# A change to a kernel

A Trainium2 kernel in raw Bass. Each change is traced through the code before it is run; then its result is given, and at the end why.

## The inputs

From the reference program:

~~~python
D_MODEL = 1024
BATCH = 1
SEQ = 1024
DEPTH = 1
DEC_BATCH = 8
DEC_SEQ = 8
PAST_LEN = 8192
PAGE_SIZE = 128
CONV_DIM = D_MODEL // 2
CONV_W = 3
GLA_HEADS = 4
GLA_DK = D_MODEL // 2
GLA_DV = D_MODEL
GLA_HEAD_K = GLA_DK // GLA_HEADS
GLA_HEAD_V = GLA_DV // GLA_HEADS
GLA_GATE_RANK = 16
GLA_GATE_TAU = 16.0
GLA_CHUNK = 16
PEER_HEADS = 8
PEER_NKEYS = 128
PEER_EXPERTS = PEER_NKEYS * PEER_NKEYS
PEER_QDIM = 256
PEER_HALF = PEER_QDIM // 2
PEER_TOPK = 16
PEER_BLOCK = 128
N_MOD = 6
EPS = 1e-6
IN_SIZES = (CONV_DIM, CONV_DIM, CONV_DIM, GLA_DK, GLA_DK, GLA_DV, GLA_DV, D_MODEL, D_MODEL, GLA_GATE_RANK)
W_IN_COLS = sum(IN_SIZES)
kernel_name = "hybrid_conv_gla_peer_decoder_step"
_drawn_inputs = setup_inputs
def setup_inputs(seed: int = 0) -> dict:
    key = jax.random.key(seed)
    ks = jax.random.split(key, 26)
    def nrm(k, shape, scale):
        return jax.random.normal(k, shape, jnp.float32) * scale
    def gain(k, width):
        return 1.0 + nrm(k, (DEPTH, width), 0.05)
    return {
        'x_prompt': nrm(ks[0], (BATCH, SEQ, D_MODEL), 1.0),
        'x_sample': nrm(ks[1], (DEC_BATCH, DEC_SEQ, D_MODEL), 1.0),
        'c_prompt': nrm(ks[2], (BATCH, D_MODEL), 1.0),
        'c_sample': nrm(ks[3], (DEC_BATCH, D_MODEL), 1.0),
        'state_conv': nrm(ks[4], (DEPTH, DEC_BATCH, CONV_W - 1, CONV_DIM), 1.0),
        'state_gla': nrm(ks[5], (DEPTH, DEC_BATCH, GLA_HEADS, GLA_HEAD_K, GLA_HEAD_V), 1.0),
        'norm_mix_pre': gain(ks[6], D_MODEL),
        'norm_mix_post': gain(ks[7], D_MODEL),
        'norm_ffn_pre': gain(ks[8], D_MODEL),
        'norm_ffn_post': gain(ks[9], D_MODEL),
        'w_ada': nrm(ks[10], (DEPTH, D_MODEL, N_MOD * D_MODEL), 0.5 * D_MODEL ** -0.5),
        'b_ada': nrm(ks[11], (DEPTH, N_MOD * D_MODEL), 0.02),
        'w_in': nrm(ks[12], (DEPTH, D_MODEL, W_IN_COLS), D_MODEL ** -0.5),
        'conv_w': nrm(ks[13], (DEPTH, CONV_W, CONV_DIM), CONV_W ** -0.5),
        'conv_b': nrm(ks[14], (DEPTH, CONV_DIM), 0.02),
        'w_alpha': nrm(ks[15], (DEPTH, GLA_GATE_RANK, GLA_DK), GLA_GATE_RANK ** -0.5),
        'b_alpha': nrm(ks[16], (DEPTH, GLA_DK), 0.1),
        'gla_norm_w': gain(ks[17], GLA_DV),
        'w_proj_a': nrm(ks[18], (DEPTH, CONV_DIM, D_MODEL), CONV_DIM ** -0.5),
        'w_proj_b': nrm(ks[19], (DEPTH, GLA_DV, D_MODEL), GLA_DV ** -0.5),
        'w_out': nrm(ks[20], (DEPTH, D_MODEL, D_MODEL), D_MODEL ** -0.5),
        'peer_wq': nrm(ks[21], (DEPTH, D_MODEL, PEER_HEADS * PEER_QDIM), D_MODEL ** -0.5),
        'peer_subkeys': nrm(ks[22], (DEPTH, PEER_HEADS, 2, PEER_NKEYS, PEER_HALF), PEER_HALF ** -0.5),
        'peer_u': nrm(ks[23], (DEPTH, PEER_EXPERTS, D_MODEL), D_MODEL ** -0.5),
        'peer_v': nrm(ks[24], (DEPTH, PEER_EXPERTS, D_MODEL), PEER_HEADS ** -0.5),
    }
def setup_inputs(seed=0):
    import zlib
    import numpy as np
    out = dict(_drawn_inputs(seed))
    spreads = {}
    factors = {'norm_ffn_post': 3.907, 'conv_b': 2.772}
    for name, (base, spread) in spreads.items():
        noise = np.random.default_rng([zlib.crc32(name.encode()), seed]).standard_normal(out[name].shape)
        drawn = base * np.exp(spread * noise) if base else spread * noise
        out[name] = __import__('jax').numpy.asarray(drawn.astype(out[name].dtype))
    for name, factor in factors.items():
        out[name] = (out[name] * factor).astype(out[name].dtype)
    return out
~~~

## The kernel

This version passes the check below. Parts that the changes do not touch are left out, as marked.

~~~python
import numpy as np
import concourse.bass as bass
from concourse import mybir
from concourse.alu_op_type import AluOpType as ALU
from contextlib import ExitStack
F32 = mybir.dt.float32
F32R = mybir.dt.float32r
BF16 = mybir.dt.bfloat16
U32 = mybir.dt.uint32
ACT = mybir.ActivationFunctionType
AX = mybir.AxisListType
P = 128
D = 1024
KD = D // P
SEQ = 1024
NSEQ, LSEQ = 8, 8
T = SEQ + NSEQ * LSEQ
NC = 1 + NSEQ
NT = -(-T // P)
TAIL = T - (NT - 1) * P
NST = NT - 1 + NSEQ
TB = [(0, 384), (384, 384), (768, 320)]
CC = D // 2 // P
CW = 3
H, DK, DV = 4, 128, 256
RANK = 16
TAU = 16.0
LV = 7
PH, NK, TOPK = 8, 128, 16
HK = PH * TOPK
STRIPS = ((0, 0, 1, 16), (16, 1, 4, 8), (40, 4, 16, 4))
PAIRED = 88
GR = 32
EPS = 1e-6
LOWEST = -3.0e38
# ... lines 36 to 42 stand in the diff
GATE1, GAIN2, SHIFT2, GATE2 = range(NROW)
class Steps:
    def __init__(self, eng, sem, base=0):
        self.eng, self.sem, self.base, self.n = eng, sem, base, 0
    def __call__(self, ins, passed=None):
        self.n += 1
        ins.then_inc(self.sem, 1)
        self.eng.wait_ge(self.sem, self.base + self.n)
        if passed is not None:
            self.eng.sem_inc(passed, 1)
def rows(t):
    return P if t < NT - 1 else TAIL
def col(t):
    return t * P if t < 2 else EARLY if t == NT - 1 else LATE + (t - 2) * P
def per_sequence(ap):
    return ap[:, :, None].broadcast_to([P, NSEQ, LSEQ])
def chunk_masks():
    sums = np.zeros((2, LV + 2, P, P), np.float32)
    pairs = np.zeros((2, LV + 1, P, P), np.float32)
    j, i = np.arange(P)[:, None], np.arange(P)[None, :]
    for kind, (n, size) in enumerate([(P, P), (TAIL, LSEQ)]):
        ok = (j < n) & (i < n)
        for l in range(LV):
            half = 1 << l
            if 2 * half > size:
                continue
            mid = i // (2 * half) * (2 * half) + half
            sums[kind, l] = ok & (((i >= mid) & (j >= mid) & (j <= i)) | ((i < mid) & (j > i) & (j < mid)))
            pairs[kind, l] = ok & (i // (2 * half) == j // (2 * half)) & (i >= mid) & (j < mid)
        start = i // size * size
        sums[kind, LV] = ok & (j >= start) & (j <= i)
        sums[kind, LV + 1] = ok & (j > i) & (j < start + size)
        pairs[kind, LV] = ok & (i == j)
    return sums.transpose(2, 0, 1, 3).copy(), pairs.transpose(2, 0, 1, 3).copy()
class Scope:
    def __init__(self, nc, name):
        self.nc, self.name, self.tensors, self.engines, self.sems = nc, name, ExitStack(), ExitStack(), []
    def __enter__(self):
        return self
    def __exit__(self, *a):
        self.engines.close()
        if self.sems:
            self.nc.clear_and_free_semaphores(self.sems)
            self.nc.all_engine_barrier()
        self.tensors.close()
    def sb(self, name, shape, dt=F32):
        return self.tensors.enter_context(self.nc.sbuf_tensor(f"{self.name}_{name}", shape, dt))
    def ps(self, name, shape):
        return self.tensors.enter_context(self.nc.psum_tensor(f"{self.name}_{name}", shape, F32))
    def sem(self, name):
        self.sems.append(self.nc.alloc_semaphore(f"{self.name}_{name}"))
        return self.sems[-1]
    def block(self):
        return self.engines.enter_context(self.nc.Block())
def project3(nc, banks, w_hi, w_lo, rhs_hi, rhs_lo, nk):
    for bank, (t0, n) in zip(banks, TB):
        for k in range(nk):
            hi, lo = rhs_hi[:, k, t0:t0 + n], rhs_lo[:, k, t0:t0 + n]
            nc.tensor.matmul(bank[:, 0:n], w_hi[:, k, :], hi, start=(k == 0), stop=False)
            nc.tensor.matmul(bank[:, 0:n], w_hi[:, k, :], lo, start=False, stop=False)
            last = nc.tensor.matmul(bank[:, 0:n], w_lo[:, k, :], hi, start=False, stop=(k == nk - 1))
        yield last
def split(nc, pool, hi, lo, raw, high, low, count):
    nc.gpsimd.tensor_copy(hi, raw).then_inc(high, 1)
    pool.wait_ge(high, count)
    nc.gpsimd.tensor_tensor(lo, raw, hi.bitcast(F32), ALU.subtract).then_inc(low, 1)
def norm_squares(nc, act, s, src, sq, ready=None, chunks=range(KD)):
    for k in chunks:
        if ready is not None:
            act.wait_ge(ready, k + 1)
        if k >= 2:
            act.wait_ge(s["summed"], k - 1)
        nc.scalar.activation(sq[:, k % 2, :], src[:, k, :], ACT.Square).then_inc(s["squared"], 1)
def norm_sums(nc, pe, s, ones, sq, banks, chunks=range(KD)):
    for k in chunks:
        pe.wait_ge(s["squared"], k + 1)
        for bank, (t0, n) in zip(banks, TB):
            last = nc.tensor.matmul(bank[:, 0:n], ones[:, :], sq[:, k % 2, t0:t0 + n],
                                    start=(k == 0), stop=(k == KD - 1))
        last.then_inc(s["summed"], 1)
# ... lines 123 to 130 left out
def modulate(nc, step, out, src, rstd, tmp, gain, shift, done, chunks=range(KD)):
    for k in chunks:
# ... lines 133 to 135 left out
        for a, b in ((0, EARLY), (LATE, T)):
# ... lines 137 to 142 left out
def condition_phase(nc, A, G):
    with Scope(nc, "cond") as sc:
# ... lines 145 to 148 left out
        x = sc.sb("x", [P, KD, T])
# ... lines 150 to 156 left out
        sq = sc.sb("sq", [P, 2, T])
        root = sc.sb("root", [P, T])
        tmp = sc.sb("tmp", [P, T])
# ... lines 160 to 299 left out
def heads_phase(nc, A, G):
    with Scope(nc, "gla") as sc:
# ... lines 302 to 311 left out
        q, k = sc.sb("q", [P, T]), sc.sb("k", [P, T])
# ... lines 313 to 316 left out
        r = sc.sb("r", [P, 2, T])
        o = sc.sb("o", [P, 2, T])
# ... lines 319 to 335 left out
        sg = v[:].rearrange("p t e -> p (t e)")[:, 0:2 * T].rearrange("p (e t) -> p e t", e=2)
        flat = soft[:].rearrange("p t d -> p (t d)")[:, 0:T]
# ... lines 338 to 549 left out
        def _(act):
# ... lines 551 to 556 left out
            with act.Fori(0, H) as i:
# ... lines 558 to 561 left out
                steps = Steps(act, M["act_own"], 4 * i)
# ... lines 563 to 567 left out
                for part in (soft[:, 0:NT - 1, :], soft[0:TAIL, NT - 1, :]):
                    steps(nc.scalar.activation(part, part, ACT.Exp, scale=-1.0))
                for n, part in ((P, soft[:, 0:NT - 1, :]), (TAIL, soft[0:TAIL, NT - 1, :])):
                    steps(nc.scalar.activation(part, part, ACT.Ln, bias=G["one"][0:n, 0:1]))
# ... lines 572 to 717 left out
BT = 4
FRONT = 4
class Part:
    def __init__(self, index, first, last):
# ... lines 722 to 725 left out
        self.samples = NT - 1 in ORDER[first:last]
        self.prompt = self.n - TAIL * self.samples
        self.first = col(ORDER[first])
        self.scored = [i for i, u in enumerate(self.tiles) if u in SCORED]
        self.dotted = [i for i, u in enumerate(self.tiles) if u not in SCORED]
PARTS = [Part(i, a, b) for i, (a, b) in enumerate(BLOCKS)]
class Stream:
    def __init__(self, sc, sources, by_vector, raws=4, pairs=4):
        self.sources, self.by_vector, self.raws, self.pairs = sources, by_vector, raws, pairs
        self.raw = sc.sb("w", [P, raws, KD, P])
        self.hi, self.lo = sc.sb("w_hi", [P, pairs, KD, P], F32R), sc.sb("w_lo", [P, pairs, KD, P], F32R)
        self.landed = [sc.sem(f"w_in{b}") for b in range(raws)]
        self.high, self.low, self.used = sc.sem("w_high"), sc.sem("w_low"), sc.sem("w_used")
    def bring(self, sp, i):
        if i < len(self.sources):
            if i >= self.raws:
                sp.wait_ge(self.low, i - self.raws + 1)
            src = self.sources[i]
            sp.dma_start(self.raw[:, i % self.raws, 0:src.shape[1]], src).then_inc(self.landed[i % self.raws], 16)
    def make_high(self, nc, act, i):
        if i < len(self.sources):
            nk = self.sources[i].shape[1]
            act.wait_ge(self.landed[i % self.raws], 16 * (i // self.raws) + 16)
            if i >= self.pairs:
                act.wait_ge(self.used, i - self.pairs + 1)
            nc.scalar.activation(self.hi[:, i % self.pairs, 0:nk], self.raw[:, i % self.raws, 0:nk], ACT.Copy).then_inc(self.high, 1)
    def make_low(self, nc, pool, i):
        if i < len(self.sources) and i not in self.by_vector:
            nk = self.sources[i].shape[1]
            pool.wait_ge(self.high, i + 1)
            nc.gpsimd.tensor_tensor(self.lo[:, i % self.pairs, 0:nk], self.raw[:, i % self.raws, 0:nk],
                                    self.hi[:, i % self.pairs, 0:nk].bitcast(F32), ALU.subtract).then_inc(self.low, 1)
    def make_low_on_vector(self, nc, dve, i):
        if i < len(self.sources) and i in self.by_vector:
            nk = self.sources[i].shape[1]
            if i - 1 not in self.by_vector:
                dve.wait_ge(self.low, i)
            dve.wait_ge(self.high, i + 1)
            nc.vector.tensor_tensor(self.lo[:, i % self.pairs, 0:nk], self.raw[:, i % self.raws, 0:nk],
                                    self.hi[:, i % self.pairs, 0:nk].bitcast(F32), ALU.subtract).then_inc(self.low, 1)
    def start(self, nc, sp=None, act=None, pool=None):
        for i in range(self.pairs):
            if sp is not None:
                self.bring(sp, i)
            if act is not None:
                self.make_high(nc, act, i)
            if pool is not None:
                self.make_low(nc, pool, i)
    def product(self, nc, pe, i, out, x, between):
        nk = self.sources[i].shape[1]
        w_hi, w_lo = self.hi[:, i % self.pairs], self.lo[:, i % self.pairs]
        pe.wait_ge(self.low, i + 1)
        for k in range(nk):
            pe.wait_ge(x.low, x.lows(k))
            nc.tensor.matmul(out, w_hi[:, k, :], x.hi[:, k, :], start=(k == 0), stop=False)
            nc.tensor.matmul(out, w_hi[:, k, :], x.lo[:, k, :], start=False, stop=False)
            last = nc.tensor.matmul(out, w_lo[:, k, :], x.hi[:, k, :], start=False, stop=(k == nk - 1))
            if k == nk - 1:
                last.then_inc(self.used, 1)
            between(k + 1, nk)
class Halves:
    def __init__(self, sc, tag, chunks, n, source, group, slots=2):
        self.groups, self.group, self.slots, self.source = chunks // group, group, slots, source
        self.raw = sc.sb(f"{tag}_raw", [P, slots, group, n])
        self.hi, self.lo = sc.sb(f"{tag}_hi", [P, chunks, n], F32R), sc.sb(f"{tag}_lo", [P, chunks, n], F32R)
        self.landed = [sc.sem(f"{tag}_in{b}") for b in range(slots)]
        self.high, self.low = sc.sem(f"{tag}_high"), sc.sem(f"{tag}_low")
    def lows(self, k):
        return k // self.group + 1
    def fetch(self, sp, g):
        if g >= self.slots:
            sp.wait_ge(self.low, g - self.slots + 1)
        sp.dma_start(self.raw[:, g % self.slots], self.source(g)).then_inc(self.landed[g % self.slots], 16)
    def make_high(self, nc, act, g):
        here = slice(g * self.group, (g + 1) * self.group)
        act.wait_ge(self.landed[g % self.slots], 16 * (g // self.slots + 1))
        nc.scalar.activation(self.hi[:, here, :], self.raw[:, g % self.slots], ACT.Copy).then_inc(self.high, 1)
    def make_low(self, nc, dve, g):
        here = slice(g * self.group, (g + 1) * self.group)
        dve.wait_ge(self.high, g + 1)
        nc.vector.tensor_tensor(self.lo[:, here, :], self.raw[:, g % self.slots], self.hi[:, here, :].bitcast(F32),
                                ALU.subtract).then_inc(self.low, 1)
class Gather:
    NUV, NZ, ND, NH, NS, AHEAD, AHEAD_V = 9, 3, 4, 6, 8, 4, 12
    NIDX = 6
    def __init__(self, nc, A, G, sc):
        self.nc, self.A, self.G, self.PS = nc, A, G, G["PS"]
        self.uv = sc.sb("uv", [P, 2 * self.NUV, D])
        self.idx, self.gate = sc.sb("idx", [P, self.NIDX, P], U32), sc.sb("gate", [P, self.NIDX, P])
        self.spot = sc.sb("spot", [P, self.NIDX, P], U32)
        self.zw = sc.sb("zw", [P, self.NZ * BT, 2 * GR - 1])
        self.halves, self.pre = sc.sb("halves", [P, self.ND, 2, BT]), sc.sb("pre", [P, self.ND, BT])
        self.score = sc.sb("score", [P, self.NS, BT])
        self.ge = sc.sb("ge", [P, self.ND, BT])
        self.hT = sc.sb("hT", [3 * GR, self.NH, D], BF16)
        self.sel, self.sel_in = sc.sb("sel", [3 * GR, GR], BF16), sc.sb("sel_in", [3 * GR, GR])
        self.y = sc.sb("y", [P, D])
        names = "sel_in ready idx_set h_spread dotted summed gelled weighed v_mm y_out y_saved".split()
        self.M = {n: sc.sem(n) for n in names}
        self.uv_in = [sc.sem(f"uv_in{b}") for b in range(2 * self.NUV)]
        self.s_in = [sc.sem(f"s_in{b}") for b in range(self.NS)]
        self.h_in = [sc.sem(f"h_in{b}") for b in range(self.NH)]
        self.tokens = []
        self.groups = []
        for u in range(NT):
            g = rows(ORDER[u]) // GR
            self.groups += [(u, j) for j in range(g) if u not in SCORED]
            self.tokens += [(u, c, j) for c in range(GR) for j in range(g)]
        self.scored = [u in SCORED for u, c, j in self.tokens]
        self.before = [next(n for n, k in enumerate(self.tokens) if k[0] == u) for u in range(NT)] + [T]
        self.last_of = {g: max(n for n, k in enumerate(self.tokens) if (k[0], k[2]) == g) for g in self.groups}
        self.h_at = [max([self.before[u] - 24, 0] + ([self.last_of[self.groups[g - self.NH]] + 1] if g >= self.NH else []))
                     for g, (u, j) in enumerate(self.groups)]
        assert all(self.h_at[g] <= self.before[u] + j for g, (u, j) in enumerate(self.groups))
        assert self.h_at == sorted(self.h_at)
        self.rank = [0]
        self.place, self.landed, self.freed = [], [], []
        uses = [0] * (2 * self.NUV)
        owner = {}
        at = 0
        for n, alone in enumerate(self.scored):
            wide = 1 if alone else 2
            slot = at % (2 * self.NUV)
            assert slot + wide <= 2 * self.NUV
            self.rank.append(self.rank[-1] + (not alone))
            uses[slot] += 1
            self.place.append(slot)
            self.landed.append(16 * uses[slot])
            had = [owner[slot + i] for i in range(wide) if slot + i in owner]
            self.freed.append(max(had) // BT + 1 if had else 0)
            for i in range(wide):
                owner[slot + i] = n
            at += wide
        self.scored_before = [sum(self.scored[0:BT * q:BT]) for q in range(T // BT + 1)]
        self.part_of = {u: part.index for part in PARTS for u in part.tiles}
        self.at = {e: 0 for e in ("pool", "pe", "act", "dve", "sp")}
        self.loaded, self.limit = 0, T
        self.ready_tiles = set()
    def steps(self, engine, upto, end=T):
        upto = min(upto, end)
        first = self.at[engine]
        self.at[engine] = max(first, upto)
        return range(first, upto)
    def fetch(self, pool, upto):
        far = self.AHEAD_V if upto < T and self.scored[upto] else self.AHEAD
        for n in self.steps("pool", min(upto + far, self.limit) if upto else 0):
            u, c, j = self.tokens[n]
            q, e = divmod(n, BT)
            if n == self.before[u]:
                pool.wait_ge(self.M["idx_set"], u + 1)
            if self.freed[n]:
                pool.wait_ge(self.M["v_mm"], self.freed[n])
            at, slot = j * GR + c, self.place[n]
            index = lambda of: bass.IndirectOffsetOnAxis(ap=of[:, u % self.NIDX, at:at + 1], axis=0)
            if not self.scored[n]:
                self.nc.gpsimd.indirect_dma_start(out=self.uv[:, slot:slot + 2, :].rearrange("p s d -> p (s d)"), out_offset=None,
                                                  in_=self.A["uv"], in_offset=index(self.idx)).then_inc(self.uv_in[slot], 16)
                continue
            s = self.scored_before[q]
            if e == 0 and s >= self.NS:
                pool.wait_ge(self.M["gelled"], q - self.NS + 1)
            self.nc.gpsimd.indirect_dma_start(out=self.uv[:, slot, :], out_offset=None,
                                              in_=self.A["uv"].rearrange("e (s d) -> (e s) d", s=2), in_offset=index(self.idx)
                                              ).then_inc(self.uv_in[slot], 16)
            self.nc.gpsimd.indirect_dma_start(out=self.score[:, s % self.NS, e:e + 1], out_offset=None,
                                              in_=self.A[f"scores{self.part_of[u]}"].rearrange("d p (s o) -> (d p s) o", o=1), in_offset=index(self.spot)
                                              ).then_inc(self.s_in[s % self.NS], 16)
    def spread(self, pe, upto):
        nc, M, PS = self.nc, self.M, self.PS
        for s in self.steps("pe", 2 * upto if isinstance(upto, int) else int(2 * upto), 2 * T):
            n, f = divmod(s, 2)
            u, c, j = self.tokens[n]
            if s == 0:
                pe.wait_ge(M["ready"], 2)
            if not self.scored[n]:
                g = self.groups.index((u, j))
                if c == 0 and f == 0:
                    pe.wait_ge(self.h_in[g % self.NH], 48 * (g // self.NH) + 48)
                if self.rank[n]:
                    pe.wait_ge(M["dotted"], 2 * self.rank[n] + f - 1)
                nc.tensor.matmul(PS[:, f, :], self.sel[:, c:c + 1].broadcast_to([3 * GR, P]), self.hT[:, g % self.NH, f * 512:(f + 1) * 512],
                                 start=True, stop=True).then_inc(M["h_spread"], 1)
            if n >= BT and f == 1 and n % BT in (1, 2):
                self.summed(pe, n // BT - 1, n % BT - 1)
        if self.at["pe"] == 2 * T and upto >= T:
            for e in range(2):
                self.summed(pe, T // BT - 1, e)
    def summed(self, pe, q, e):
        nc, M, PS = self.nc, self.M, self.PS
        u = self.tokens[BT * q][0]
        if e == 0:
            pe.wait_ge(M["weighed"], q + 1)
            if BT * q == self.before[u]:
                pe.wait_ge(M["y_out"], u)
        for n in range(BT * q, BT * q + BT):
            u, c, j = self.tokens[n]
            z = n % (self.NZ * BT)
            if self.scored[n] and e == 0:
                pe.wait_ge(self.uv_in[self.place[n]], self.landed[n])
            v = self.place[n] + (not self.scored[n])
            last = nc.tensor.matmul(PS[j * GR:(j + 1) * GR, 2 + e, :], self.zw[:, z, GR - 1 - c:2 * GR - 1 - c],
                                    self.uv[:, v, e * 512:(e + 1) * 512],
                                    start=(c == 0), stop=(c == GR - 1), skip_group_check=True)
        if e:
            last.then_inc(M["v_mm"], 1)
    def gelu(self, act, upto):
        nc, M = self.nc, self.M
        for n in self.steps("act", upto):
            u = self.tokens[n][0]
            if n % BT == BT - 1:
                q = n // BT
                s = self.scored_before[q]
                if self.scored[n]:
                    act.wait_ge(self.s_in[s % self.NS], 16 * BT * (s // self.NS + 1))
                    pre = self.score[:, s % self.NS, :]
                else:
                    act.wait_ge(M["summed"], q - s + 1)
                    pre = self.pre[:, q % self.ND, :]
                if q >= self.ND:
                    act.wait_ge(M["weighed"], q - self.ND + 1)
                nc.scalar.activation(self.ge[:, q % self.ND, :], pre, ACT.Gelu_apprx_tanh).then_inc(M["gelled"], 1)
            if u and n == self.before[u] + 2:
                self.emptied(act, u - 1)
        if self.at["act"] == T and upto >= T:
            self.emptied(act, NT - 1)
    def emptied(self, act, u):
        m = rows(ORDER[u])
        act.wait_ge(self.M["v_mm"], self.before[u + 1] // BT)
        if u:
            act.wait_ge(self.M["y_saved"], 16 * u)
        self.nc.scalar.activation(self.y[0:m, :], self.PS[0:m, 2:4, :].rearrange("p b d -> p (b d)"), ACT.Copy).then_inc(self.M["y_out"], 1)
    def dots(self, dve, upto):
        nc, M, PS = self.nc, self.M, self.PS
        for n in self.steps("dve", upto):
            q, e = n // BT, n % BT
            s, d = self.place[n], (n // BT) % self.ND
            if self.scored[n]:
# ... lines 963 to 966 left out
            if e == 0 and q >= self.ND:
                dve.wait_ge(M["gelled"], q - self.ND + 1)
# ... lines 969 to 975 left out
            if e == BT - 1:
# ... lines 977 to 979 left out
        if self.at["dve"] == T and upto >= T:
            self.weigh(dve, T // BT - 1)
    def weigh(self, dve, q):
        u, c, j = self.tokens[BT * q]
        dve.wait_ge(self.M["gelled"], q + 1)
        if q >= self.NZ:
            dve.wait_ge(self.M["v_mm"], q - self.NZ + 1)
        cs = BT // (rows(ORDER[u]) // GR)
        gate = self.gate[:, u % self.NIDX, 0:rows(ORDER[u])].rearrange("p (j c) -> p c j", c=GR)[:, c:c + cs, :]
        z = BT * (q % self.NZ)
        self.nc.vector.tensor_tensor(self.zw[:, z:z + BT, GR - 1].rearrange("p (c j) -> p c j", c=cs),
                                     self.ge[:, q % self.ND, :].rearrange("p (c j) -> p c j", c=cs), gate,
                                     ALU.mult).then_inc(self.M["weighed"], 1)
    def turn(self, sp, upto):
        nc, M, A = self.nc, self.M, self.A
        for n in self.steps("sp", upto):
            u = self.tokens[n][0]
            while self.loaded < len(self.groups) and self.h_at[self.loaded] <= n:
# ... lines 998 to 1000 left out
                if g >= self.NH:
                    sp.wait_ge(M["h_spread"], 2 * self.rank[self.last_of[self.groups[g - self.NH]]] + 2)
                for piece in range(3):
                    sp.dma_start(self.hT[piece * GR:(piece + 1) * GR, g % self.NH, :],
                                 A["pieces"][t, piece, j * GR:(j + 1) * GR, :]).then_inc(self.h_in[g % self.NH], 16)
# ... lines 1006 to 1010 left out
class Turns:
    def __init__(self, lo, hi, steps):
        self.lo, self.hi, self.steps = lo, hi, steps
    def before(self):
        return self.upto(-1)
    def upto(self, j):
        return self.lo + (self.hi - self.lo) * (j + 2) // (self.steps + 1)
# ... lines 1018 to 1579 left out
def pick_phase(nc, A, G, part, gat, w, w0, h_hi, h_lo, best, place, lo, hi):
    with Scope(nc, f"pick{part.index}") as sc:
# ... lines 1582 to 1599 left out
        scored, nd = part.scored, len(part.scored)
# ... lines 1601 to 1612 left out
        upto = lambda j: turns.upto(j - early) if j >= early else lo
        @block.sync
        def _(sp):
            def keep(c):
                for i, t in enumerate(scored):
# ... lines 1618 to 1640 left out
        def _(pe):
            def chunk(j):
# ... lines 1643 to 1645 left out
                for i, t in enumerate(scored):
# ... lines 1647 to 1702 left out
        def _(dve):
# ... lines 1704 to 1770 left out
            for j in range(NJ):
# ... lines 1772 to 1779 left out
                if q == 1 and i:
                    t, here = i - 1, (u0 + i - 1) % gat.NIDX
                    dve.wait_ge(r_out, 2 * i)
                    if t not in scored:
# ... lines 1784 to 1786 left out
                    done = scored.index(t)
# ... lines 1788 to 1799 left out
def last_phase(nc, A, G, gat):
    with Scope(nc, "fin") as sc:
# ... lines 1802 to 1810 left out
        assert at == sorted(at) and all(b - a >= 12 for a, b in zip(at, at[1:])) and at[-1] < T - 16
# ... lines 1812 to 1817 left out
        def _(sp):
# ... lines 1819 to 1822 left out
                if u >= 2:
                    sp.wait_ge(saved[u % 2], 16 * (u // 2))
                if u < NT - 1:
                    sp.wait_ge(gat.M["y_saved"], 16 * u + 16)
                    sp.dma_start(y[0:R[u], u % 2, :], A["y"][u, 0:R[u], :]).then_inc(y_in[u % 2], 16)
                sp.dma_start(x2[0:R[u], u % 2, :], A["x2"][u, 0:R[u], :]).then_inc(x2_in[u % 2], 16)
            def keep(u):
                sp.wait_ge(done, u + 1)
                sp.dma_start(A["out_y"][u, 0:R[u], :], mine(u)).then_inc(saved[u % 2], 16)
            for u in range(NT - 1):
                gat.turn(sp, at[u] - 8)
                bring(u)
                gat.turn(sp, at[u] + 3)
                keep(u)
            bring(NT - 1)
            gat.turn(sp, T)
            keep(NT - 1)
            for b in range(2):
                sp.wait_ge(saved[b], 16 * ((NT + 1 - b) // 2))
        @block.gpsimd
        def _(pool):
            gat.fetch(pool, T)
        @block.tensor
        def _(pe):
            gat.spread(pe, T)
        @block.scalar
        def _(act):
            def roots(u):
                m, b = R[u], u % 2
                act.wait_ge(squared, u + 1)
                nc.scalar.activation(root[0:m, b:b + 1], ss[0:m, b:b + 1], ACT.Ln, bias=G["eps"][0:m, 0:1],
                                     scale=1.0 / D).then_inc(logged, 1)
                act.wait_ge(logged, u + 1)
                nc.scalar.activation(root[0:m, b:b + 1], root[0:m, b:b + 1], ACT.Exp, scale=-0.5).then_inc(rooted, 1)
            for u in range(NT - 1):
                gat.gelu(act, at[u])
                roots(u)
            gat.gelu(act, T)
            roots(NT - 1)
        @block.vector
        def _(dve):
            def squares(u):
                m, b = R[u], u % 2
                if u < NT - 1:
                    dve.wait_ge(y_in[b], 16 * (u // 2) + 16)
                else:
                    dve.wait_ge(gat.M["y_out"], NT)
                if u >= 2:
                    dve.wait_ge(rooted, u - 1)
                if u:
                    dve.wait_ge(squared, u)
                nc.vector.tensor_tensor_reduce(junk[0:m, :], mine(u), mine(u), 1.0, 0.0, ALU.mult, ALU.add,
                                               ss[0:m, b:b + 1]).then_inc(squared, 1)
            def finish(u):
                m, b = R[u], u % 2
                dve.wait_ge(rooted, u + 1)
                dve.wait_ge(gain_in, 16 + 16 * NSEQ)
                nc.vector.scalar_tensor_tensor(out=mine(u), in0=mine(u), scalar=root[0:m, b:b + 1],
                                               in1=(gain_s if u == sample else gain)[0:m, :], op0=ALU.mult, op1=ALU.mult).then_inc(scaled, 1)
                dve.wait_ge(scaled, u + 1)
                dve.wait_ge(x2_in[b], 16 * (u // 2) + 16)
                nc.vector.tensor_tensor(mine(u), mine(u), x2[0:m, b, :], ALU.add).then_inc(done, 1)
            for u in range(NT - 1):
                gat.dots(dve, at[u])
                squares(u)
                gat.dots(dve, at[u] + 2)
                finish(u)
            gat.dots(dve, T)
            squares(NT - 1)
            finish(NT - 1)
def prepare_phase(nc, A, gat):
    with Scope(nc, "ready") as sc:
        block = sc.block()
        @block.sync
        def _(sp):
            sp.dma_start(gat.sel_in[:], A["sel"]).then_inc(gat.M["sel_in"], 16)
        @block.gpsimd
        def _(pool):
            nc.gpsimd.memset(gat.zw[:], 0.0).then_inc(gat.M["ready"], 1)
        @block.scalar
# ... lines 1903 to 1909 stand in the diff
        for name, shape in (("ones", [P, P]), ("ident", [P, P]), ("iota", [P, NK]), ("eps", [P, 1]), ("one", [P, 1]),
                            ("carry", [P, CC, CW - 1])):
            G[name] = top.sb(name, shape)
        G["m_mm"], G["cleared"] = top.sem("m_mm"), top.sem("cleared")
        with Scope(nc, "stream") as route:
            G["h_hi"], G["h_lo"] = route.sb("h_hi", [P, KD, T], F32R), route.sb("h_lo", [P, KD, T], F32R)
            condition_phase(nc, A, G)
            heads_phase(nc, A, G)
        with Scope(nc, "peer") as peer:
            gat = Gather(nc, A, G, peer)
            prepare_phase(nc, A, gat)
            with Scope(nc, "flow") as flow:
                once = ([A["w_conv"][c, q] for c in range(CC) for q in range(3)] + [A["w_gate_ab"][d, q] for d in range(KD) for q in range(2)] +
                        [A[name][d] for d in range(KD) for name in ("w_proj_a", "w_proj_b")] +
                        [A["w_out"][d] for d in range(KD)] + [A["w_query"][i] for i in range(2 * PH)])
                table = [A["u_chunks"][c, k] for c in range(NCHUNK) for k in range(NKP)]
                sources, by_vector = [], set()
                for part in PARTS:
                    part.w0 = len(sources)
                    sources += once + (table if part.scored else [])
                    if part.index and PARTS[part.index - 1].scored:
                        by_vector |= set(range(part.w0 + 4, len(sources) + 4))
                w = Stream(flow, sources, by_vector)
                lo, done = 0, 0
                for part in PARTS:
                    w0 = part.w0
                    shares = SHARES[part.index]
                    end = gat.before[part.tiles[part.scored[0]]] if part.scored else shares[-1]
                    marks = [lo + (end - lo) * sum(shares[:i]) // sum(shares) for i in range(len(shares) + 1)]
                    part.m_before = done
                    gat.limit = min([gat.before[part.tiles[i]] for i in part.scored], default=T)
                    done += 4 * len(part.tiles)
                    with Scope(nc, f"join{part.index}") as join:
                        a_in = join.sb("a_in", [P, CC, part.n])
                        mix_phase(nc, A, G, part, gat, w, w0, a_in, marks[0], marks[1])
                        merge_phase(nc, A, G, part, gat, w, w0 + 28, a_in, marks[1], marks[2])
                    with Scope(nc, f"mid{part.index}") as mid:
                        m_rows = mid.sb("m", [P, len(part.tiles), D])
                        out_phase(nc, A, G, part, gat, w, w0 + 44, m_rows, marks[2], marks[3])
                        norm_phase(nc, A, G, part, gat, m_rows, marks[3], marks[4])
                    gat.ready_tiles |= set(part.tiles)
                    with Scope(nc, f"lists{part.index}") as lists:
                        shape = [P, len(part.tiles), 2 * PH, TOPK]
                        best, place = lists.sb("best", shape), lists.sb("place", shape, U32)
                        h_hi, h_lo = (lists.sb(q, [P, KD, part.n], F32R) for q in ("h_hi", "h_lo"))
                        keys_phase(nc, A, G, part, gat, w, w0 + 52, h_hi, h_lo, best, place, marks[4], marks[5])
                        pick_phase(nc, A, G, part, gat, w, w0 + 68, h_hi, h_lo, best, place, marks[5], marks[6])
                    lo, gat.limit = marks[6], T
            last_phase(nc, A, G, gat)
def chunked(a):
    a = np.asarray(a)
    a = a.reshape(a.shape[:-1] + (-1, P))
    return np.ascontiguousarray(np.moveaxis(a, -1, 0))
def blocks_of(w):
    k, n = w.shape
    return np.ascontiguousarray(w.reshape(k // P, P, n // P, P).transpose(2, 1, 0, 3))
def arrange(i):
    i = {k: np.asarray(v) for k, v in i.items()}
    sizes = (D // 2, D // 2, D // 2, H * DK, H * DK, H * DV, H * DV, D, D, RANK)
    cuts = np.cumsum((0,) + sizes)
    part = [i["w_in"][0][:, a:b] for a, b in zip(cuts[:-1], cuts[1:])]
    bg, cg, hin, q, k, v, r, ga, gb = (blocks_of(p) for p in part[:9])
    x = np.concatenate([i["x_prompt"].reshape(SEQ, D), i["x_sample"].reshape(NSEQ * LSEQ, D)]).T
    sums, pairs = chunk_masks()
    seq_rows = (np.arange(TAIL)[:, None] // LSEQ == np.arange(NSEQ)[None, :]).astype(np.float32)
    sel = (np.arange(3 * GR)[:, None] % GR == np.arange(GR)[None, :]).astype(np.float32)
    a = {
        "x": np.concatenate([x[:, t * P:t * P + rows(t)] for t in ORDER], 1).reshape(KD, P, T),
        "cond": chunked(np.concatenate([i["c_prompt"], i["c_sample"]])).transpose(0, 2, 1),
        "ada_bias": chunked(i["b_ada"][0]),
        "gains": chunked(np.concatenate([i["norm_mix_pre"], i["norm_mix_post"], i["norm_ffn_pre"], i["norm_ffn_post"]])),
        "w_ada": i["w_ada"][0].reshape(KD, P, 12, 512).transpose(2, 1, 0, 3),
        "w_low": part[9].reshape(KD, P, RANK).transpose(1, 0, 2),
        "w_alpha": np.concatenate([i["w_alpha"][0], i["b_alpha"]]),
        "gla_norm": chunked(i["gla_norm_w"][0]),
        "seq_rows": seq_rows, "mask_sums": sums, "mask_pairs": pairs,
        "w_heads": np.stack([q, k, v[0::2], v[1::2], r[0::2], r[1::2]], 1),
        "state": i["state_gla"][0].transpose(1, 2, 0, 3),
        "conv_w": chunked(i["conv_w"][0]), "conv_b": chunked(i["conv_b"][0]),
        "conv_state": chunked(i["state_conv"][0]).transpose(0, 3, 1, 2),
# ... lines 1990 to 1996 left out
        "u_chunks": i["peer_u"][0].T.reshape(NKP, KPAIR, P, NCHUNK, CHUNK).transpose(3, 0, 2, 1, 4).reshape(NCHUNK, NKP, P, KD, P),
        "x_rows": np.stack([np.pad(x.T[t * P:(t + 1) * P], ((0, P - rows(t)), (0, 0))) for t in ORDER]),
# ... lines 1999 to 2003 left out
_SCRATCH = {"ob": (NB, P, H, 2, MOST), "h1": (NB, P, KD, MOST), "rows": (NROW, NC, D), "sig": (NB, KD, P, 2, MOST),
            "merged": (NB, P, KD, MOST), "x2": (NT, P, D), "h2": (NT, P, KD, P), "pieces": (NT, 3, P, D), "y": (NT, P, D),
            **{f"scores{part.index}": (len(part.scored), P, NK * NK) for part in PARTS if part.scored}}
def kernel(**inputs):
# ... lines 2008 to 2023 left out
    y = y[:T]
# ... lines 2025 to 2029 left out
~~~

## The check

Each version is built for the chip and then run in the instruction-level simulator with its race detector on. The run must end, and the outputs must be finite and agree with the reference within bounds. A version can fail by a data race, a semaphore race, a deadlock, NaN or inf, wrong values, a read of memory that it has not written, or a refusal by the build. The simulator fills memory that was never written with NaN and refuses most reads of bytes that still belong to an earlier tile.

## Change 1, to the kernel above

~~~diff
--- before.py
+++ after.py
@@ -36,7 +36,7 @@
 ORDER = (0, 1, NT - 1) + tuple(range(2, NT - 1))
 EARLY = 2 * P
 LATE = EARLY + NSEQ * LSEQ
-SCORED = frozenset((3, 4, 5, 7, 8))
+SCORED = frozenset((6, 7, 8))
 CHUNK, KPAIR = 512, 2
 NCHUNK, NKP = NK * NK // CHUNK, KD // KPAIR
 NROW = 4
@@ -1903,7 +1903,7 @@
         def _(act):
             act.wait_ge(gat.M["sel_in"], 16)
             nc.scalar.activation(gat.sel[:], gat.sel_in[:], ACT.Copy).then_inc(gat.M["ready"], 1)
-SHARES = {0: (0, 0, 0, 0, 0, 24), 1: (45, 25, 20, 20, 40, 148), 2: (95, 52, 36, 45, 62, 222)}
+SHARES = {0: (0, 0, 0, 0, 0, 24), 1: (94, 50, 38, 42, 90, 100), 2: (86, 42, 38, 38, 60, 120)}
 def hybrid_decoder(nc, A):
     with Scope(nc, "all") as top:
         G = {"PS": top.ps("PS", [P, 8, 512])}
~~~

### Trace

1. Hunk one: `SCORED` goes from {3,4,5,7,8} to {6,7,8}. It feeds `groups`, `scored`, `place`, `landed`, `freed`, `scored_before`, `_SCRATCH`, `part.scored`, `sources`, `by_vector` and `gat.limit`. Hunk two: `SHARES[1]` and `SHARES[2]` change, which moves the marks where each phase hands the gather on.

2. Sizes: T=1088, NT=9, TAIL=64, and position 2 is the tail. `before` = 0,128,256,320,448,576,704,832,960,1088. `BLOCKS` is left out. The old shares of part 2 sum to 512 = 832-320, which fits parts of positions 0-2, 3-5 and 6-8.

3. Do six `hT` slots serve 22 groups? Group 6 takes group 0's slot: `h_at`=125, limit 130. Groups 16 and 17 give 445 and 446 against 450 and 451. Groups 20 and 21 give 573 and 574 against 578 and 579. The list 296, 424, 445, 446, 552, 573, 574 is sorted. Both asserts hold.

4. Does a wide token straddle the ring of 18? Tokens 0..703 start on even slots, and the last even slot is 16. Token 704 has `at`=1408, slot 4, width 1. The placement assert holds. The scored quads are one contiguous run, so quad `s-NS` is really `q-NS`, which matches the `gelled` wait.

5. Tables: part 1 has none now, so `scores1` is absent, and its tokens take the `uv` branch. `scores2` has three planes, as `scores1` had; its largest flat index is below 3*128*16384 = 6291456. `by_vector` becomes empty because `PARTS[1].scored` is empty, so Pool makes every low and increments `low` in one order. `make_low` and `make_low_on_vector` test the same set, so no low is missing or doubled.

6. Index slots: positions 6, 7, 8 reuse slots 0, 1, 2 of `NIDX`=6. Part 2's picking starts at `marks[5]`, computed below as 515, past token 320. Old rows are consumed by then.

7. Marks of part 1: `part.scored` is empty, so `end = shares[-1]` = 100, `lo`=24, and the sum is 414. `24 + 76*S//414` for S=94,144,182,224,314,414 gives 41, 50, 57, 65, 81, 100. Part 2: `lo`=100, `end`=704, sum 384, giving 235, 301, 361, 420, 515, 704. These are slower or faster paces, but they are also phase ends.

8. Can a phase end at each mark? `fetch(upto)` issues unscored tokens through `upto+3`. Token n reuses the slots of n-9, so it waits for `v_mm >= (n-9)//4+1`. `spread(upto)` handles tokens through `upto-1`, and quad q increments `v_mm` only at token 4q+6 (`n % BT` equal to 2).

9. Mark 41: token 44 reuses 35, quad 8, `v_mm`>=9. PE passes token 38, so 9 arrives. Mark 50: token 53 reuses 44, quad 11, so Pool waits for `v_mm` 12. PE through token 49 has made its last increment at token 46, quad 10, value 11. Quad 11 is summed at token 50, which belongs to the next phase.

10. Can the next phase begin? `Turns.upto(steps-1)` is exactly `hi`, so merge ends at 50. The phase's `Scope` exit runs `all_engine_barrier()` after its semaphores are cleared. Pool is held on `v_mm` 12 before the barrier, and PE is held at the barrier before token 50. Neither moves. The merge bodies are left out; the printed `fetch`, `spread` and `Turns` give this if both engines end on `hi`.

11. Does the old version meet the same remainder? Its unscored phase ends were 24, 68, 93, 113, 133, 172, 320, 832: none is 2 modulo 4. Its 610 is, but there tokens are scored: `AHEAD_V`=12, ring distance 18, so the last fetched token 621 reuses 603, quad 150, summed at 606, before 609. That closes it. A remainder of 2 inside a phase is also harmless, provided PE can reach its next turn.

12. Other new marks: 57, 65, 81, 100, 235, 301, 361, 420, 515 have remainders 1, 1, 1, 0, 3, 1, 1, 0, 3, all harmless. At 704 `limit` stops the fetch at token 703, quad (694)//4=173, summed at 698.

13. Weighing: tables, slots, groups and index reuse close. What remains is the end of part 1's merge at token 50, where Pool needs an increment that PE gives only after the barrier. The forecast is a hang there, with some doubt because Pool's calls in that phase are left out.

Verdict before the run: it deadlocks (chance of passing: 35 in 100).

### Result

The version deadlocked.

~~~text
DeadlockException: Deadlock detected!
simulate(): machine quiescent with 5 timeline(s) still parked — deadlock:
  Core 0: PL waits for PE, PE waits for PL.
  The program has branches, so an instruction said to be still to come may never run.
  Core 0: PL is stuck at I-9244 (RegisterMove, just before kernel.py:881): peer_v_mm (Sem110) is 11 and must be >= 12. PE I-10043 (Matmult, kernel.py:926) would add 1, but comes 25 instructions after I-9925, where PE is stuck; 260 more instructions would add to it.
  Core 0: PE is stuck at I-9925 (EventSemaphore, just after kernel.py:782): barrier_Pool_Activation_PE_DVE_SP_release (Sem97) is 0 and must be >= 1. PL I-9932 (EventSemaphore, just before kernel.py:85) would add 4, but comes 6 instructions after I-9244, where PL is stuck; 26 more instructions would add to it.
  Core 0: DVE is stuck at I-9927 (EventSemaphore, just after kernel.py:1241): barrier_Pool_Activation_PE_DVE_SP_release (Sem97) is 0 and must be >= 1. PL I-9932 (EventSemaphore, just before kernel.py:85) would add 4, but comes 6 instructions after I-9244, where PL is stuck; 26 more instructions would add to it.
  Core 0: SP is stuck at I-9929 (EventSemaphore): barrier_Pool_Activation_PE_DVE_SP_release (Sem97) is 0 and must be >= 1. PL I-9932 (EventSemaphore, just before kernel.py:85) would add 4, but comes 6 instructions after I-9244, where PL is stuck; 26 more instructions would add to it.
  ... the rest is left out
~~~

## Trying a fix

Steps 9 and 10 found it: Pool waits for `peer_v_mm` 12 for token 53; PE, at 11, stands at the barrier before token 50. The new `SHARES[1]` sets that end. Rounding in `marks` lets PE finish quad 11, and guards every other phase end with remainder 2.

~~~diff
--- before.py
+++ after.py
@@ -1937,4 +1937,5 @@
                     end = gat.before[part.tiles[part.scored[0]]] if part.scored else shares[-1]
                     marks = [lo + (end - lo) * sum(shares[:i]) // sum(shares) for i in range(len(shares) + 1)]
+                    marks = [m + (m % BT == 2) for m in marks]
                     part.m_before = done
                     gat.limit = min([gat.before[part.tiles[i]] for i in part.scored], default=T)
~~~

Mark 50 becomes 51 and no other mark moves. Pool then fetches through token 54, which reuses token 45 in quad 11; PE sums that quad at token 50 and raises `v_mm` to 12 before the barrier. Merge and out change pace slightly. The remaining risk is a later hang inside part 2, where Pool now makes every low, with bodies left out. A pass is more likely than not. Chance of passing: 74 in 100.

The patched version passed the check.

The pass confirms that an end at 51 lets both engines reach the barrier, and that no second fault stood behind the hang; the patched version was not run on a chip. The patch cures the fault. It gives up one token of the requested split at mark 50, and would shift a scored end such as the old 610 too, which did not need it. `fetch` keeps its fixed distance; the remainder test fits only `AHEAD` 4 and this ring.

## Why change 1 failed

A phase may end only where the highest `self.freed` that `fetch` waits for is no more than what `spread` has posted by then. The rule comes from the code's own counts. Before the change the unscored ends inside the parts kept it only because the old `SHARES` gave none of them remainder 2; the scored end 610 has remainder 2 and kept it by the distances of step 11. The skill's debugging page lists unsatisfiable semaphore waits as a cause of hangs, so a chip would hang too (not run).

The trace in hindsight. The trace's forecast was right, and steps 8 to 10 decided it. The marks of step 7 and the old ends of step 11 recount correctly. The patched version moved only the mark 50 and passed, which bears out step 12 on the others.

Step 10 is right that `all_engine_barrier()` stands after the clear, but likely wrong to take it for the barrier at which the engines wait. `self.engines.close()` stands before `clear_and_free_semaphores`, and the message puts Pool's release just before a line that counts back to that clear. The blocking barrier is therefore likely the one at the block's closing, before any clear.

Step 2's parts rested on left-out `BLOCKS`, and step 10 on left-out merge bodies. The first result settles the doubt about Pool's calls: Pool did reach the wait for 12.

To carry over. When phase ends move in a kernel that prefetches by a fixed distance, compare at each end the highest release the prefetch waits for with the count the consumer has posted before the barrier, remainders modulo the batch size included.
